# A change to a kernel

A Trainium2 kernel in Tile. Each change is traced through the code before it is run; then its result is given, and at the end why.

## The inputs

From the reference program:

~~~python
D_MODEL = 1024
BATCH = 1
SEQ = 2048
DEPTH = 1
DEC_BATCH = 8
DEC_SEQ = 8
PAST_LEN = 4096
PAGE_SIZE = 128
HEAD_DIM = 64
D_ATTN = D_MODEL // 2
D_RWKV = D_MODEL - D_ATTN
N_HEADS = D_ATTN // HEAD_DIM
N_KV_HEADS = 2
GQA_GROUP = N_HEADS // N_KV_HEADS
D_KV = N_KV_HEADS * HEAD_DIM
WINDOW = 128
BLOCK = 128
ROPE_THETA = 10000.0
RWKV_HEADS = D_RWKV // HEAD_DIM
D_DECAY_LORA = 32
D_A_LORA = 32
D_GATE_LORA = 96
D_SHIFT = 3 * D_RWKV + D_DECAY_LORA + D_A_LORA + D_GATE_LORA
D_IN = D_ATTN + 2 * D_KV + D_SHIFT
D_FF = 2816
CONV_W = 3
RMS_EPS = 1e-6
GN_EPS = 64e-5
NEG_INF = -1e30
kernel_name = "hymba_swa_sink_rwkv7_convffn_step"
_drawn_inputs = setup_inputs
def setup_inputs(seed: int = 0) -> dict:
    key = jax.random.key(seed)
    ks = jax.random.split(key, 32)
    nrm = lambda i, shape, s: jax.random.normal(ks[i], shape, jnp.float32) * s
    unif = lambda i, shape, lo, hi: jax.random.uniform(ks[i], shape, jnp.float32, lo, hi)
    L = DEPTH
    return {
        "x_prompt": nrm(0, (BATCH, SEQ, D_MODEL), 1.0),
        "x_sample": nrm(1, (DEC_BATCH, DEC_SEQ, D_MODEL), 1.0),
        "cache_k_win": nrm(2, (L, DEC_BATCH, WINDOW, N_KV_HEADS, HEAD_DIM), 1.0),
        "cache_v_win": nrm(3, (L, DEC_BATCH, WINDOW, N_KV_HEADS, HEAD_DIM), 1.0),
        "state_shift": nrm(4, (L, DEC_BATCH, D_SHIFT), 1.0),
        "state_wkv": nrm(5, (L, DEC_BATCH, RWKV_HEADS, HEAD_DIM, HEAD_DIM), 0.3),
        "state_conv": nrm(6, (L, DEC_BATCH, CONV_W - 1, D_FF), 1.0),
        "g_pre_mix": 1.0 + nrm(7, (L, D_MODEL), 0.05),
        "w_in": nrm(8, (L, D_MODEL, D_IN), D_MODEL ** -0.5),
        "attn_sinks": nrm(9, (L, N_HEADS), 0.5),
        "mu_shift": unif(10, (L, D_SHIFT), 0.0, 1.0),
        "w0": unif(11, (L, D_RWKV), -1.5, 1.5),
        "w_decay_up": nrm(12, (L, D_DECAY_LORA, D_RWKV), 0.1),
        "a0": nrm(13, (L, D_RWKV), 0.1),
        "w_a_up": nrm(14, (L, D_A_LORA, D_RWKV), 0.1),
        "w_g_up": nrm(15, (L, D_GATE_LORA, D_RWKV), D_GATE_LORA ** -0.5),
        "k_k": 0.85 + nrm(16, (L, D_RWKV), 0.05),
        "k_a": 1.0 + nrm(17, (L, D_RWKV), 0.05),
        "r_k": nrm(18, (L, RWKV_HEADS, HEAD_DIM), 0.1),
        "gn_w": 1.0 + nrm(19, (L, D_RWKV), 0.05),
        "gn_b": nrm(20, (L, D_RWKV), 0.01),
        "w_out": nrm(21, (L, D_MODEL, D_MODEL), D_MODEL ** -0.5),
        "g_post_mix": 1.0 + nrm(22, (L, D_MODEL), 0.05),
        "g_pre_ffn": 1.0 + nrm(23, (L, D_MODEL), 0.05),
        "w_ffn_in": nrm(24, (L, D_MODEL, 2 * D_FF), D_MODEL ** -0.5),
        "conv_w": nrm(25, (L, CONV_W, D_FF), CONV_W ** -0.5),
        "conv_b": nrm(26, (L, D_FF), 0.01),
        "w_ffn_out": nrm(27, (L, D_FF, D_MODEL), D_FF ** -0.5),
        "g_post_ffn": 1.0 + nrm(28, (L, D_MODEL), 0.05),
    }
def setup_inputs(seed=0):
    import zlib
    import numpy as np
    out = dict(_drawn_inputs(seed))
    spreads = {}
    factors = {'attn_sinks': 8.0, 'k_k': 4.585, 'gn_b': 7.68, 'conv_b': 8.0}
    for name, (base, spread) in spreads.items():
        noise = np.random.default_rng([zlib.crc32(name.encode()), seed]).standard_normal(out[name].shape)
        drawn = base * np.exp(spread * noise) if base else spread * noise
        out[name] = __import__('jax').numpy.asarray(drawn.astype(out[name].dtype))
    for name, factor in factors.items():
        out[name] = (out[name] * factor).astype(out[name].dtype)
    return out
~~~

## The kernel

This version passes the check below. Parts that the changes do not touch are left out, as marked.

~~~python
import math
from contextlib import ExitStack
import numpy as np
import concourse.bass as bass
import concourse.tile as tile
from concourse import mybir
F32 = mybir.dt.float32
F32R = mybir.dt.float32r
I32 = mybir.dt.int32
AF = mybir.ActivationFunctionType
ALU = mybir.AluOpType
AX = mybir.AxisListType
PSUM = bass.MemoryType.PSUM
DRAM = bass.MemoryType.DRAM
D = 1024
KT = 8
HD = 64
NH = 8
WIN = 128
DB = 8
DS = 8
NS = DB * DS
FF = 2816
NF = FF // 128
DSH = 1696
RMS_EPS = 1e-6
GN_EPS = 64e-5
T = 256
CH = 64
NC_ = T // CH
TW = T + NS
NB = T // 128
CDEC = math.exp(-0.5)
NEG = -1e30
UW, GW = 288, 512 + NS
XB, WB, XT = 10, 7, 3
V_MU, V_W0, V_A0, V_KK, V_KA, V_RK, V_GW, V_GB, V_GPRE = 0, 14, 18, 22, 26, 30, 34, 38, 42
NV = 50
def newton(v, out, src, scale, eps, tmp):
    x, t = tmp
    v.tensor_scalar(out=x, in0=src, scalar1=scale, scalar2=eps, op0=ALU.mult, op1=ALU.add)
    v.tensor_scalar(out=out.bitcast(I32), in0=x.bitcast(I32), scalar1=1, scalar2=None, op0=ALU.arith_shift_right)
    v.tensor_scalar(out=out.bitcast(I32), in0=out.bitcast(I32), scalar1=-1.0, scalar2=float(0x5F3759DF), op0=ALU.mult, op1=ALU.add)
    for _ in range(3):
        v.tensor_tensor(out=t, in0=out, in1=out, op=ALU.mult)
        v.scalar_tensor_tensor(out=t, in0=t, scalar=-0.5, in1=x, op0=ALU.mult, op1=ALU.mult)
        v.scalar_tensor_tensor(out=out, in0=t, scalar=1.5, in1=out, op0=ALU.add, op1=ALU.mult)
def rsqrt(nc, pool, out, src, scale, eps, n, p, tag="nr"):
    newton(nc.vector, out, src, scale, eps, [pool.tile([128, 8], F32, tag=tag, name=f"nr{i}", bufs=2)[:p, :n] for i in range(2)])
def units(n):
    m = (n + UW - 1) // UW
    return [(i * (n // m), n // m) for i in range(m)]
class Seg:
    BUFS = {"k": 4}
    SHARED = {"v", "bv", "e", "arbk"}
    def __init__(self, c0, n, nb, nl, cl, sfx, scanm, prev, nxt):
        self.c0, self.n, self.nb, self.nl, self.cl, self.sfx = c0, n, nb, nl, cl, sfx
        self.scanm, self.prev, self.next = scanm, prev, nxt
class Mixer:
    def __init__(self, tc, nc, a, seq, oT, pools):
        self.tc, self.nc, self.a, self.seq, self.oT = tc, nc, a, seq, oT
        self.cp, self.sp, self.pp, self.dp = pools
        self.ip = self.sp
        self.gps = ExitStack()
        self.gp = self.gps.enter_context(tc.tile_pool(name="gp", bufs=2))
        self.banks = {}
        self.k_prev = None
        self.v_prev = None
        self.consts()
    def t2(self, name, w=512, p=128, dt=F32, tag="t2", bufs=None):
        t = self.sp.tile([128, w], dt, tag=tag, name=name, **({"bufs": bufs} if bufs else {}))
        return t if p == 128 else t[:p]
    def b4(self, shape, name, tag):
        return self.sp.tile(shape, F32, tag=tag, name=name, bufs={"G": 4, "s": 2, "Gs": 1, "st": 4, "um": 1}[tag])
    def ps(self, name, tag="wk"):
        tag = self.banks.get(tag, tag)
        return self.pp.tile([128, 512], F32, tag=tag, name=name, bufs={"gm": 2, "in": 1, "at": 2, "wk": 2, "py": 1}[tag])
    def rsqrt(self, out, src, scale, eps, n, p=128, tag="nr"):
        rsqrt(self.nc, self.sp, out, src, scale, eps, n, p, tag)
    def consts(self):
        nc, cp, a = self.nc, self.cp, self.a
        for n, shape in (("vec", [128, NV]), ("ident", [128, 128]), ("ones", [128, 128])):
            t = cp.tile(shape, F32, name=n)
# ... lines 84 to 87 left out
        self.omu = cp.tile([128, 14], F32, name="omu")
        v.tensor_scalar(out=self.omu, in0=vec[:, V_MU:V_MU + 14], scalar1=-1.0, scalar2=1.0, op0=ALU.mult, op1=ALU.add)
        self.hw0 = cp.tile([128, 4], F32, name="hw0")
        v.tensor_scalar(out=self.hw0, in0=vec[:, V_W0:V_W0 + 4], scalar1=0.5, scalar2=None, op0=ALU.mult)
        self.ha0 = cp.tile([128, 4], F32, name="ha0")
        v.tensor_scalar(out=self.ha0, in0=vec[:, V_A0:V_A0 + 4], scalar1=0.5, scalar2=None, op0=ALU.mult)
        self.hka = cp.tile([128, 4], F32, name="hka")
        v.tensor_scalar(out=self.hka, in0=vec[:, V_KA:V_KA + 4], scalar1=0.5, scalar2=None, op0=ALU.mult)
        self.oka = cp.tile([128, 4], F32, name="oka")
        v.tensor_scalar(out=self.oka, in0=vec[:, V_KA:V_KA + 4], scalar1=-0.5, scalar2=1.0, op0=ALU.mult, op1=ALU.add)
        self.scanm = cp.tile([128, TW], F32, name="scanm")
# ... lines 99 to 101 left out
        self.carry = cp.tile([128, 14, 1], F32, name="carry")
        nc.gpsimd.memset(self.carry, 0.0)
        self.nshift = cp.tile([128, 14, 8], F32, name="nshift")
        nc.gpsimd.memset(self.nshift, 0.0)
        self.S = []
        for i in range(2):
            s = cp.tile([128, 4, 128], F32, name=f"S{i}")
            nc.vector.memset(s, 0.0)
            self.S.append(s)
        self.si = 0
    def more_consts(self):
        nc, cp, a = self.nc, self.cp, self.a
        for n, shape in (("sel", [128, 32]), ("blockones", [128, 128]),
                         ("wkmask", [128, 128]), ("amask", [128, 256]), ("sink", [128, 8]), ("g_up", [96, 512]),
                         ("smask", [128, 128]), ("samask", [128, 160]), ("ssink", [128, 2]), ("sshift", [128, 14, 8])):
            t = cp.tile(shape, F32, name=n)
            nc.sync.dma_start(out=t, in_=a[n])
            setattr(self, n, t)
    def stacks(self):
# ... lines 121 to 126 left out
        for j in range(2):
            w = cp.tile([96, 512], F32R, name=f"lw{j}")
# ... lines 129 to 131 left out
            nc.vector.tensor_tensor(out=w[64:96], in0=raw[q], in1=w[q].bitcast(F32), op=ALU.subtract)
            self.lw.append(w)
        raw = self.t2("sraw", tag="pT", bufs=2)[0:8]
        nc.sync.dma_start(out=raw, in_=a["sel2"])
        self.sel2 = cp.tile([40, 512], F32R, name="sel2")
        self.d2 = cp.tile([40, TW], F32R, name="d2")
# ... lines 138 to 141 left out
    def stack(self, t, s, j):
        nc = self.nc
        x = self.sp.tile([96, s.n], F32R, tag=f"ls{j}" + s.sfx, name="ls", bufs=1)
        q, o = slice(32 * j, 32 * j + 32), slice(32 - 32 * j, 64 - 32 * j)
        nc.scalar.copy(out=x[q], in_=t[q])
        nc.vector.tensor_copy(out=x[64:96], in_=t[q])
        nc.vector.tensor_tensor(out=x[o], in0=t[q], in1=x[q].bitcast(F32), op=ALU.subtract)
        return x
    def vcol(self, base, i, p=128):
        return self.vec[:p, base + i:base + i + 1]
    def prep_x(self, t0, n, c0):
# ... lines 153 to 155 left out
        ss = sp.tile([128, 4], F32, tag="ss", name="ss", bufs=2)
        w = min(n, 128)
        for i in range(nt):
            for h in range(2):
                xt = self.t2("xt", tag="pT", bufs=2)
                nc.sync.dma_start(out=xt[:w], in_=a["x"][t0 + 128 * i:t0 + 128 * i + w, 512 * h:512 * h + 512])
                nc.scalar.activation(out=xt[:w], in_=xt[:w], func=AF.Square, accum_out=ss[:w, 2 * h + i:2 * h + i + 1])
        nc.vector.tensor_tensor(out=ss[:w, :nt], in0=ss[:w, :nt], in1=ss[:w, 2:2 + nt], op=ALU.add)
        rs = sp.tile([128, 4], F32, tag="rs", name="rs", bufs=2)
        self.rsqrt(rs[:w, :nt], ss[:w, :nt], 1.0 / D, RMS_EPS, nt, w)
        pb = self.ps("rb_ps", "in")
        for i in range(nt):
            dg = sp.tile([128, 128], F32, tag="dg", name="dg", bufs=1)
# ... lines 169 to 172 left out
        for k in range(KT):
            xr = self.t2("xr", w=T, tag="e", bufs=6)
            nc.sync.dma_start(out=xr[:, :n], in_=a["xT"][:, k, t0:t0 + n])
            nc.vector.scalar_tensor_tensor(out=xr[:, :n], in0=xr[:, :n], scalar=self.vcol(V_GPRE, k), in1=rb[:, :n],
                                           op0=ALU.mult, op1=ALU.mult)
            nc.scalar.copy(out=xhi[:, k, c0:c0 + n], in_=xr[:, :n])
            nc.vector.tensor_tensor(out=xlo[:, k, c0:c0 + n], in0=xr[:, :n], in1=xhi[:, k, c0:c0 + n].bitcast(F32), op=ALU.subtract)
    def gemm(self, src, m):
# ... lines 181 to 184 left out
        for k0 in (0, KT // 2):
            w = gp.tile([128, KT // 2, 128], F32, tag="w", name="w", bufs=3)
            nc.sync.dma_start(out=w[:, :, :m], in_=src[:, k0:k0 + KT // 2, :])
            wh = gp.tile([128, KT // 2, 128], F32R, tag="wh", name="wh", bufs=3)
            nc.scalar.copy(out=wh[:, :, :m], in_=w[:, :, :m])
            wl = gp.tile([128, KT // 2, 128], F32R, tag="wl", name="wl", bufs=3)
            nc.gpsimd.tensor_tensor(out=wl[:, :, :m], in0=w[:, :, :m], in1=wh[:, :, :m].bitcast(F32), op=ALU.subtract)
            halves.append((k0, wh, wl))
        ps = self.ps("gm", "gm")
        for k0, wh, wl in halves:
# ... lines 195 to 197 left out
        for k0, wh, wl in halves:
# ... lines 199 to 201 left out
    def f(self, s, tag, name, bufs):
        own = s.sfx and tag not in Seg.SHARED
        return self.sp.tile([128, s.n], F32, tag=tag + s.sfx if own else tag, name=name + s.sfx, bufs=Seg.BUFS.get(tag, 1) if own else bufs)
    def shift(self, i, pss, tag, bufs):
# ... lines 206 to 208 left out
        for s, ps in zip(self.segs, pss):
            r3 = lambda t: t.rearrange("p (b l) -> p b l", l=s.nl)
            out = self.f(s, tag, tag, bufs)
            h = sp.tile([128, s.nb, s.nl + 1], F32, tag="h" + s.sfx, name="h", bufs=2)[:m]
# ... lines 213 to 217 left out
            nc.vector.scalar_tensor_tensor(out=r3(out[:m]), in0=h[:, :, 0:s.nl], scalar=self.vcol(V_MU, i, m), in1=r3(hm),
                                           op0=ALU.mult, op1=ALU.add)
            outs.append(out)
        return outs
    def rwkv_inputs(self):
# ... lines 223 to 229 left out
        for s, t in zip(segs, sg):
# ... lines 231 to 233 left out
            s.EC = self.sp.tile([128, s.n // s.cl, 4], F32, tag="ec" + s.sfx, name="ec", bufs=2)
        ks = []
        pss = [self.ps("ss_ps", "in") for _ in segs]
        for p in range(4):
            kk = self.shift(p, self.gemm(a["w_all"][p], 128), "k", 4)
            for s, k, ps in zip(segs, kk, pss):
                k2 = self.f(s, "e", "k2", 6)
                nc.scalar.activation(out=k2, in_=k, func=AF.Square, scale=self.vcol(V_KK, p))
                nc.tensor.matmul(ps[0:8, :s.n], self.sel[:, 8 * p:8 * p + 8], k2, start=p == 0, stop=p == 3)
            ks.append(kk)
        for s, ps in zip(segs, pss):
            d2 = self.f(s, "e", "d2", 6)[0:8]
# ... lines 246 to 255 left out
    def pair_inputs(self, s, p, k, r, vt):
# ... lines 257 to 267 left out
        v.tensor_tensor_scan(out=L, data0=s.scanm, data1=L, initial=0.0, op0=ALU.mult, op1=ALU.add)
        r3 = lambda t: t.rearrange("p (c t) -> p c t", t=s.cl)
        e1 = sp.tile([128, n // s.cl, s.cl + 1], F32, tag="e1" + s.sfx, name="e1", bufs=2)
        nc.gpsimd.memset(e1[:, :, 0:1], 1.0)
# ... lines 272 to 274 left out
        ar = sp.tile([128, n // 64, 128], F32, tag="arbk", name="ar", bufs=16)
        bk = sp.tile([128, n // 64, 128], F32, tag="arbk", name="bk", bufs=16)
        half = lambda t, i: t[:, :, 64 * i:64 * i + 64].rearrange("p m (c t) -> p (m c) t", t=s.cl) if n > 64 and s.cl == 64 \
            else t[:, 0, 64 * i:64 * i + 64].rearrange("p (c t) -> p c t", t=s.cl)
        v.tensor_scalar(out=b1, in0=tha, scalar1=0.5, scalar2=0.5, op0=ALU.mult, op1=ALU.add)
        v.tensor_tensor(out=b1, in0=b1, in1=e2, op=ALU.mult)
# ... lines 281 to 294 left out
        v.tensor_tensor(out=bv, in0=vt, in1=pb, op=ALU.mult)
        s.AR.append(ar), s.BK.append(bk), s.V.append(vt), s.BV.append(bv)
    def scores(self, G, ars, bks, mask):
        nc = self.nc
        pe, po = self.ps("sc_e"), self.ps("sc_o")
        for p in range(4):
            nc.tensor.matmul(pe[:, 128 * p:128 * p + 128], bks[p][0:64], ars[p][0:64], start=True, stop=True)
            nc.tensor.matmul(po[:, 128 * p:128 * p + 128], bks[p][64:128], ars[p][64:128], start=True, stop=True)
        m = mask.unsqueeze(1).to_broadcast([128, 4, 128])
        Gv = G.rearrange("p (q e) t -> p e q t", e=2)
        for i, ps in enumerate((pe, po)):
            nc.vector.tensor_tensor(out=Gv[:, i], in0=ps.rearrange("p (q t) -> p q t", t=128), in1=m, op=ALU.mult)
        return G
    def invert(self, Gs, steps):
        nc, sp, v = self.nc, self.sp, self.nc.vector
        n = len(Gs)
        nb = n * 16
        full = steps > 32
        dg = self.dp.tile([128, 1024], F32, tag="dg", name="dgr")
        for c, G in enumerate(Gs):
            for b in range(2):
                q = slice(32 * b, 32 * b + 32)
# ... lines 317 to 319 left out
        gb = self.ip.tile([128, 32, 32], F32, tag="iv", name="gb", bufs=3)
        nc.sync.dma_start(out=gb[:nb], in_=dg[:nb, :].rearrange("q (s t) -> q s t", t=32))
        tt = self.ip.tile([128, 32, 32], F32, tag="iv", name="tt", bufs=3)
        tmp = self.ip.tile([128, 32, 32], F32, tag="iv", name="tmp", bufs=3)
        nc.gpsimd.memset(tt[:nb], 0.0)
        nc.gpsimd.memset(tt[:nb].rearrange("q s t -> q (s t)")[:, 0:1024:33], 1.0)
        for j in range(31):
            c0 = j // steps * steps
            i1 = min(32, c0 + steps)
            m, w = i1 - j - 1, j + 1 - c0
            if m == 0:
# ... lines 331 to 337 left out
        dx = self.dp.tile([128, 1024], F32, tag="dx", name="dxr")
        nc.sync.dma_start(out=dx[:nb, :], in_=xx[:nb].rearrange("q s t -> q (s t)"))
        if full:
            dt = self.dp.tile([128, 1024], F32, tag="dt", name="dtr")
            nc.scalar.dma_start(out=dt[:nb, :], in_=tt[:nb].rearrange("q s t -> q (s t)"))
        for c, G in enumerate(Gs):
# ... lines 344 to 347 left out
            if full:
                zt = sp.tile([64, 256], F32, tag="zt", name="zt", bufs=2)
# ... lines 350 to 360 left out
    def bk_tok(self, bks, name):
        nc = self.nc
        ps = self.ps("bkt")
        for p in range(4):
            nc.tensor.transpose(ps[:, 128 * p:128 * p + 128], bks[p], self.ident)
        t = self.t2(name, tag="bkt", bufs=2)
        nc.scalar.copy(out=t, in_=ps)
        return t
    def solve(self, G, uv, state):
# ... lines 370 to 374 left out
        for p in range(4):
            ls = state(p)
            for i, (l, r) in enumerate(ls):
                nc.tensor.matmul(pr[0:64, 128 * p:128 * p + 128], l, r, start=False, stop=p == 3 and i == len(ls) - 1)
        rhs = self.t2("rhs", tag="rhs", bufs=2)[0:64]
# ... lines 380 to 384 left out
    def outputs(self, py, G, uv, state):
        nc = self.nc
        hq = [slice(64 * h, 64 * h + 64) for h in range(NH)]
        for p in range(4):
            for i, (l, r) in enumerate(state(p)):
                nc.tensor.matmul(py[:, 128 * p:128 * p + 128], l, r, start=p == 0 and i == 0, stop=False)
        for h in range(NH):
            nc.tensor.matmul(py[:, hq[h]], G[:, h, 64:128], uv[:, hq[h]], start=False, stop=h == NH - 1)
    def chain(self, s, Gs):
        nc, sp, v = self.nc, self.sp, self.nc.vector
        AR, BK, V, EC = s.AR, s.BK, s.V, s.EC
# ... lines 396 to 400 left out
        for c in range(NC_):
            if c % 2 == 0:
# ... lines 403 to 409 left out
                y = self.t2("y", tag="y", bufs=2)
                ys.append(y)
            uv, G = uvs[c], Gs[c]
            bkt = self.bk_tok([b[:, c, :] for b in BK], "bkt")
            S, Sn = self.S[self.si], self.S[1 - self.si]
            self.si = 1 - self.si
            se = sp.tile([128, 4, 64], F32, tag="se", name="se", bufs=1)
            ec = EC[:, c, :].unsqueeze(2).to_broadcast([128, 4, 64])
            for q in hh:
                nc.gpsimd.tensor_tensor(out=se[q], in0=S[q, :, q], in1=ec[q], op=ALU.mult)
            self.solve(G, uv, lambda p: [(AR[p][:, c, 0:64], S[:, p, :])])
            pS = self.ps("pS")
            for p in range(4):
# ... lines 423 to 426 left out
            if c % 2 == 0:
                py = self.ps("py", "py")
            self.outputs(y_rows(py, c), G, uv, lambda p: [(AR[p][:, c, 64:128], S[:, p, :])])
            if c % 2 == 1:
                nc.scalar.copy(out=y, in_=py)
        return ys
    def groupnorm(self, y, w=128):
        nc, sp, v = self.nc, self.sp, self.nc.vector
        y3 = y[:w].rearrange("q (h d) -> q h d", d=HD)
        st = sp.tile([128, 8], F32, tag="st", name="st", bufs=4)[:w]
# ... lines 437 to 441 left out
        var = sp.tile([128, 8], F32, tag="st", name="var", bufs=4)[:w]
        v.tensor_reduce(out=var, in_=sq.rearrange("q (h d) -> q h d", d=HD), op=ALU.add, axis=AX.X)
        rs = sp.tile([128, 8], F32, tag="st", name="rsg", bufs=4)[:w]
        self.rsqrt(rs, var, 1.0 / HD, GN_EPS, 8, w, "nrg")
        v.tensor_tensor(out=y3, in0=y3, in1=rs.unsqueeze(2).to_broadcast([w, 8, HD]), op=ALU.mult)
    def finish(self, ys, s, t0):
        nc, v = self.nc, self.nc.vector
        n, BV, sg = s.n, s.BV, s.sg
        for p in range(0, 4, 2):
# ... lines 451 to 455 left out
            for j in range(2):
                for i, y in enumerate(ys):
                    w = min(128, n - 128 * i)
                    nc.tensor.transpose(pt3[:, j, 128 * i:128 * i + w], y[:w, 128 * (p + j):128 * (p + j) + 128], self.ident[:w, :w])
# ... lines 460 to 462 left out
            v.tensor_tensor(out=o3, in0=o3, in1=pg3, op=ALU.mult)
            nc.sync.dma_start(out=self.oT[4 + p:6 + p, :, t0:t0 + n].rearrange("j q t -> q j t"), in_=o3)
    def qkv(self, g):
        nc, sp, a, v = self.nc, self.sp, self.a, self.nc.vector
        segs = self.segs
        for s in segs:
            c = self.seq if s.sfx else T * g
            s.tabs = [self.f(s, x, x, 1) for x in ("cosT", "sinT")]
            for t, x in zip(s.tabs, ("cosT", "sinT")):
                nc.scalar.dma_start(out=t, in_=a[x][:, c:c + s.n])
            s.q = sp.tile([128, 4, s.n], F32, tag="q" + s.sfx, name="q", bufs=1)
            s.kx = self.f(s, "kx", "kx", 2)
        for i in range(5):
            for s, ps in zip(segs, self.gemm(a["w_all"][12 + i], 128)):
                dst = s.q[:, i] if i < 4 else s.kx
                raw, sw = self.f(s, "e", "qraw", 6), self.f(s, "e", "qsw", 6)
                nc.scalar.copy(out=raw, in_=ps)
# ... lines 480 to 485 left out
        for s, ps in zip(segs, self.gemm(a["w_all"][17], 128)):
# ... lines 487 to 489 left out
            s.vts = sp.tile([w, s.n // w, 128], F32, tag="vt" + s.sfx, name="vts", bufs=1 if s.sfx else 2)
# ... lines 491 to 494 left out
    def softmax(self, s, w, sink, nh, kw):
        nc, sp, v = self.nc, self.sp, self.nc.vector
        small = lambda n: sp.tile([128, 8], F32, tag="sm", name=n, bufs=10)[:w, :nh]
# ... lines 498 to 509 left out
    def attend(self, g, s):
# ... lines 511 to 513 left out
        for i in range(NB):
            if i > 0:
                blocks.append(([(kx[:, 128 * i - 128:128 * i + 128], 256)], [vts[:, i - 1, :], vts[:, i, :]]))
            elif self.k_prev is not None:
                blocks.append(([(self.k_prev[:, T - 128:T], 128), (kx[:, 0:128], 128)], [self.v_prev[:, NB - 1, :], vts[:, 0, :]]))
            else:
                blocks.append(([(kx[:, 0:128], 128)], [vts[:, 0, :]]))
        self.k_prev, self.v_prev = kx, vts
        def scores(i, kv):
# ... lines 523 to 564 left out
    def sample_attend(self, sg):
# ... lines 566 to 570 left out
        qs = sp.tile([128, DB, 4, DS], F32, tag="bkt", name="qs", bufs=2)
# ... lines 572 to 574 left out
        for hb in range(2):
            s = sp.tile([128, 2, 192], F32, tag="rhs", name="ssc", bufs=2)
# ... lines 577 to 606 left out
    def sample_rwkv(self, s):
        nc, sp, a, v = self.nc, self.sp, self.a, self.nc.vector
        hh = [slice(0, 64), slice(64, 128)]
        SAR, SBK, V, SEC = [t[:, 0, :] for t in s.AR], [t[:, 0, :] for t in s.BK], s.V, s.EC
        G = s.G
# ... lines 612 to 620 left out
        for p in range(4):
            st = self.b4([128, DB, 128], "st0", "st")
            nc.gpsimd.memset(st, 0.0)
            for q in hh:
                nc.sync.dma_start(out=st[q, :, q], in_=a["s0T"][p, q])
            sts.append(st)
        def masked(x):
            def state(p):
                am = sp.tile([128, DB, 64], F32, tag="rhs", name="am", bufs=2)
                nc.gpsimd.tensor_tensor(out=am, in0=SAR[p][:, x:x + 64].unsqueeze(1).to_broadcast([128, DB, 64]), in1=bm, op=ALU.mult)
                return [(am[:, b, :], sts[p][:, b, :]) for b in range(DB)]
            return state
        self.solve(G, uv, masked(0))
        py = self.ps("spy", "py")
        self.outputs(py[0:64], G, uv, masked(64))
        y = self.t2("ysm", tag="y", bufs=1)
        nc.scalar.copy(out=y[0:64], in_=py[0:64])
        rm = sp.tile([128, DB], F32, tag="rm", name="rm", bufs=1)
        nc.scalar.dma_start(out=rm, in_=a["rowm2"])
        for p in range(4):
            um = self.b4([128, DB, 128], "um", "um")
            nc.gpsimd.tensor_tensor(out=um, in0=uv[:, 128 * p:128 * p + 128].unsqueeze(1).to_broadcast([128, DB, 128]),
                            in1=rm.unsqueeze(2).to_broadcast([128, DB, 128]), op=ALU.mult)
            st = sts[p]
            sn = sp.tile([128, DB, 64], F32, tag="rhs", name="sn", bufs=2)
            for hb in range(2):
                pS = self.ps("spS")
                nc.tensor.matmul(pS, bkt[:, 128 * p:128 * p + 128], um[:, 4 * hb:4 * hb + 4].rearrange("q b d -> q (b d)"),
                                 start=True, stop=True)
                p4 = pS.rearrange("q (b d) -> q b d", d=128)
                for q in hh:
                    v.tensor_tensor(out=sn[q, 4 * hb:4 * hb + 4], in0=p4[q, :, q], in1=st[q, 4 * hb:4 * hb + 4, q], op=ALU.add)
            nc.gpsimd.tensor_tensor(out=sn, in0=sn, in1=SEC[:, :, p].unsqueeze(2).to_broadcast([128, DB, 64]), op=ALU.mult)
            nc.sync.dma_start(out=a["o_wkv_s"][p], in_=sn)
        self.groupnorm(y, NS)
        self.finish([y], s, self.seq)
    def sample_place(self, on):
        self.sp, self.banks = (self.tp, {"wk": "gm", "py": "in", "at": "gm"}) if on else (self.ip, {})
    def sample_scores(self, sm):
        self.tp = self.gps.enter_context(self.tc.tile_pool(name="tp", bufs=1, reuse_waits="tile"))
        self.sample_place(True)
        sm.G = self.b4([128, NH, 128], "Gs", "Gs")
        self.scores(sm.G, [t[:, 0, :] for t in sm.AR], [t[:, 0, :] for t in sm.BK], self.smask)
        self.invert([sm.G], DS)
        self.sample_place(False)
    def sample(self, sm):
        nc, a = self.nc, self.a
        self.sample_place(True)
        self.sample_rwkv(sm)
        self.sample_attend(sm)
        pk = self.ps("pks", "at")
        nc.tensor.transpose(pk[:NS, 0:128], sm.kx, self.ident)
        ks = self.sp.tile([NS, 128], F32, tag="bm", name="ks", bufs=1)
        nc.scalar.copy(out=ks, in_=pk[:NS, 0:128])
        for new, old, t in (("o_k_s", "ck", ks), ("o_v_s", "cv", sm.vts[:, 0, :])):
            nc.sync.dma_start(out=a[new][:, 0:WIN - DS, :], in_=a[old][:, DS:, :])
            for b in range(DB):
                nc.scalar.dma_start(out=a[new][b, WIN - DS:, :], in_=t[DS * b:DS * b + DS])
        nc.scalar.dma_start(out=a["o_shift_s"], in_=self.nshift)
        self.sample_place(False)
    def start(self, g, sample):
        gp = self.gp
        pr = Seg(0, T, 1, T, CH, "", self.scanm[:, 0:T], self.carry, self.carry)
        sm = Seg(T, NS, DB, DS, DS, "_s", self.scanm[:, T:TW], self.sshift if sample else None, self.nshift)
        self.segs = [pr, sm] if sample else [pr]
        self.xhi = gp.tile([128, KT, TW], F32R, tag="xhi", name="xhi", bufs=1)
        self.xlo = gp.tile([128, KT, TW], F32R, tag="xlo", name="xlo", bufs=1)
        self.prep_x(T * g, T, 0)
        if sample:
            self.prep_x(self.seq, NS, T)
    def group(self, g, sample, last, nxt):
        nc, a = self.nc, self.a
        pr, sm = self.segs[0], self.segs[-1]
        self.rwkv_inputs()
        self.qkv(g)
        if nxt:
            self.start(*nxt)
        else:
            self.gps.close()
        if sample:
            self.sample_scores(sm)
        Gs = [self.scores(self.b4([128, NH, 128], "G", "G"), [t[:, c, :] for t in pr.AR], [t[:, c, :] for t in pr.BK], self.wkmask)
              for c in range(NC_)]
        self.invert(Gs, CH)
        self.attend(g, pr)
        if sample:
            self.sample(sm)
        ys = self.chain(pr, Gs)
        for y in ys:
            self.groupnorm(y)
        self.finish(ys, pr, T * g)
        if last:
            nc.scalar.dma_start(out=a["o_k"], in_=pr.kx[:, T - 128:T])
            nc.scalar.dma_start(out=a["o_v"], in_=pr.vts[:, NB - 1, :])
            nc.scalar.dma_start(out=a["o_shift"], in_=self.carry[:, :, 0])
            for q in (slice(0, 64), slice(64, 128)):
                nc.scalar.dma_start(out=a["o_wkv"][q], in_=self.S[self.si][q, :, q])
def y_rows(y, c):
    return y[64 * (c % 2):64 * (c % 2) + 64]
def mix_phase(tc, nc, a, seq, oT):
    with tc.tile_pool(name="cp", bufs=1) as cp, tc.tile_pool(name="sp", bufs=2) as sp, \
            tc.tile_pool(name="pp", bufs=2, space=PSUM) as pp, tc.tile_pool(name="dp", bufs=2, space=DRAM) as dp:
        m = Mixer(tc, nc, a, seq, oT, (cp, sp, pp, dp))
        ng = seq // T
        smp = [g == ng - 1 for g in range(ng)]
        m.start(0, smp[0])
        m.more_consts()
        m.stacks()
        for g in range(ng):
            m.group(g, smp[g], g == ng - 1, (g + 1, smp[g + 1]) if g + 1 < ng else None)
        m.gps.close()
def split_weights(nc, pool, src, bufs, parts=None):
    w = pool.tile([128, D], F32, tag="w", name="w", bufs=3)
    nc.sync.dma_start(out=w, in_=src)
    wh = pool.tile([128, D], F32R, tag="wh", name="wh", bufs=bufs)
    wl = pool.tile([128, D], F32R, tag="wl", name="wl", bufs=bufs)
    nc.scalar.copy(out=wh, in_=w)
    nc.gpsimd.tensor_tensor(out=wl, in0=w, in1=wh.bitcast(F32), op=ALU.subtract)
    return wh, wl
class FFN:
    def __init__(self, tc, nc, a, seq, oT, x2, xn, pools):
        self.tc, self.nc, self.a, self.seq, self.oT, self.x2, self.xn = tc, nc, a, seq, oT, x2, xn
        self.cp, self.sp, self.pp = pools
        cp = self.cp
        self.ones = cp.tile([128, 128], F32, name="fones")
        nc.scalar.dma_start(out=self.ones, in_=a["ones"])
        self.gT = cp.tile([128, 3 * KT], F32, name="gT")
        nc.scalar.dma_start(out=self.gT, in_=a["gT"])
        self.cw = cp.tile([128, NF, 4], F32, name="cw")
        nc.scalar.dma_start(out=self.cw, in_=a["cw"])
        self.sconv = cp.tile([128, NF, DB, 2], F32, name="sconv")
        nc.scalar.dma_start(out=self.sconv, in_=a["sconv"])
        self.nconv = cp.tile([128, NF, DB, 2], F32, name="nconv")
        self.zcar = cp.tile([128, NF, 2], F32, name="zcar")
        nc.gpsimd.memset(self.zcar, 0.0)
    def ps(self, name, tag, bufs):
        return self.pp.tile([128, 512], F32, tag=tag, name=name, bufs=bufs)
    def t(self, tag, bufs, w, dt=F32, width=UW):
        return self.sp.tile([128, width], dt, tag=tag, name=tag, bufs=bufs)[:, :w]
    def weights(self, src):
        return split_weights(self.nc, self.sp, src, WB)
    def parts(self, hi, lo, src, eng):
        self.nc.scalar.copy(out=hi, in_=src)
        eng.tensor_tensor(out=lo, in0=src, in1=hi.bitcast(F32), op=ALU.subtract)
    def square(self, acc, x, first):
        nc = self.nc
        if first:
            nc.scalar.activation(out=acc, in_=x, func=AF.Square)
        else:
            sq = self.t("sq", 2, x.shape[1])
            nc.scalar.activation(out=sq, in_=x, func=AF.Square)
            nc.gpsimd.tensor_tensor(out=acc, in0=acc, in1=sq, op=ALU.add)
    def rms(self, acc, w):
        v = self.nc.vector
        ps = self.ps("ms", "o", 4)[:, :w]
        self.nc.tensor.matmul(ps, self.ones, acc, start=True, stop=True)
        r = self.t("rb", 2, w)
        newton(v, r, ps, 1.0 / D, RMS_EPS, [self.t("nr", 2, w) for _ in range(2)])
        return r
    def mixed(self, t0, w):
        nc, a, v = self.nc, self.a, self.nc.vector
        hi, lo, m, st = [], [], [], {}
        def load():
            for k in range(KT):
                r = self.t("r", 3, w)
                nc.sync.dma_start(out=r, in_=self.oT[k, :, t0:t0 + w])
                hi.append(self.t("oh", KT, w, F32R)), lo.append(self.t("ol", KT, w, F32R))
                self.parts(hi[k], lo[k], r, v)
        def product(c):
            wh, wl = self.weights(a["w_out"][c])
            ps = self.ps("mx", "o", 4)[:, :w]
            for i, (u, x) in enumerate(((wh, hi), (wh, lo), (wl, hi))):
                for k in range(KT):
                    nc.tensor.matmul(ps, u[:, 128 * k:128 * k + 128], x[k], start=i == 0 and k == 0, stop=i == 2 and k == KT - 1)
            m.append(self.t("mx", KT, w))
            nc.scalar.copy(out=m[c], in_=ps)
            if c == 0:
                st["s"] = self.t("sa", 2, w)
            self.square(st["s"], m[c], c == 0)
        def norm():
            st["r"] = self.rms(st["s"], w)
        def residual():
            st["s"] = self.t("sa", 2, w)
            for c in range(KT):
                x = self.t("xt", XT, w)
                nc.sync.dma_start(out=x, in_=a["xT"][:, c, t0:t0 + w])
                v.scalar_tensor_tensor(out=m[c], in0=m[c], scalar=self.gT[:, c:c + 1], in1=st["r"], op0=ALU.mult, op1=ALU.mult)
                v.tensor_tensor(out=m[c], in0=m[c], in1=x, op=ALU.add)
                nc.scalar.dma_start(out=self.x2[c, :, t0:t0 + w], in_=m[c])
                self.square(st["s"], m[c], c == 0)
        def store():
            for c in range(KT):
                x = self.t("xt", XT, w)
                v.scalar_tensor_tensor(out=x, in0=m[c], scalar=self.gT[:, KT + c:KT + c + 1], in1=st["r"], op0=ALU.mult, op1=ALU.mult)
                nc.scalar.dma_start(out=self.xn[c, :, t0:t0 + w], in_=x)
        two = lambda c: lambda: [product(c + i) for i in range(2)]
        return [load, two(0), two(2), two(4), two(6), norm, residual, norm, store]
    def load(self, t0, n, sample):
        nc, v = self.nc, self.nc.vector
        np_ = n - (NS if sample else 0)
        nblk = (n + 511) // 512
        blks = [(i * (n // nblk), n // nblk) for i in range(nblk)]
        xhi, xlo = [], []
        for k in range(KT):
            hi, lo = [self.t(x, XB, n, F32R, GW) for x in ("xhi", "xlo")]
            for o, w in units(n):
                r = self.t("r", 3, w)
                nc.sync.dma_start(out=r, in_=self.xn[k, :, t0 + o:t0 + o + w])
                self.parts(hi[:, o:o + w], lo[:, o:o + w], r, v)
            xhi.append(hi), xlo.append(lo)
        return t0, n, np_, blks, xhi, xlo, sample
    def project(self, grp, accs, fc, hid, w2):
        nc, v = self.nc, self.nc.vector
        for o, w in grp[3]:
            for c in range(KT):
                q = slice(128 * c, 128 * c + 128)
                ps = self.ps("pf", "o", 4)[:, :w]
                for j in range(2):
                    (hh, hl), (wh, wl) = hid[j], w2[j]
                    nc.tensor.matmul(ps, wh[:, q], hh[:, o:o + w], start=j == 0, stop=False)
                    nc.tensor.matmul(ps, wh[:, q], hl[:, o:o + w], start=False, stop=False)
                    nc.tensor.matmul(ps, wl[:, q], hh[:, o:o + w], start=False, stop=j == 1)
                acc = accs[c][:, o:o + w]
                if fc == 0:
                    v.tensor_copy(out=acc, in_=ps)
                else:
                    v.tensor_tensor(out=acc, in0=acc, in1=ps, op=ALU.add)
            if fc == NF - 2:
                for o2, w2_ in units(w):
                    self.close([x[:, o + o2:o + o2 + w2_] for x in accs], grp[0] + o + o2, w2_, grp[-1])
    def close(self, acc, t0, w, last):
        nc, a, v = self.nc, self.a, self.nc.vector
        xs = []
        def load():
            xs.append(self.t(*(("ol", KT) if last else ("xt", XT)), w))
            nc.sync.dma_start(out=xs[-1], in_=self.x2[len(xs) - 1, :, t0:t0 + w])
        for _ in range(KT if last else XT):
            load()
        s = self.t("sa", 2, w)
        for c in range(KT):
            self.square(s, acc[c], c == 0)
        r = self.rms(s, w)
        for c in range(KT):
            x = xs[c]
            v.scalar_tensor_tensor(out=acc[c], in0=acc[c], scalar=self.gT[:, 2 * KT + c:2 * KT + c + 1], in1=r, op0=ALU.mult, op1=ALU.mult)
            v.tensor_tensor(out=x, in0=x, in1=acc[c], op=ALU.add)
            nc.scalar.dma_start(out=a["y"][c, :, t0:t0 + w], in_=x)
            if len(xs) < KT:
                load()
    def run(self, groups):
        a = self.a
        todo = None
        steps = lambda t0, n, _: [s for o, w in units(n) for s in self.mixed(t0 + o, w)]
        first = steps(*groups[0])
        m = len(first) // 2
        for i in range(m + 5):
            for j in (i, m + i - 5):
                if i < m if j == i else j >= m:
                    first[j]()
        nxt = self.load(*groups[0])
        for gi in range(len(groups)):
            grp = nxt
            t0, n, np_, blks, xhi, xlo, sample = grp
            rest = steps(*groups[gi + 1]) if gi + 1 < len(groups) else []
            accs = None
            for fc in range(0, NF, 2):
                hid = []
                for f in range(fc, fc + 2):
                    hid.append(self.hidden(f, xhi, xlo, n, np_, blks, sample))
                    if rest:
                        rest.pop(0)()
                w2 = [self.weights(a["w2"][f]) for f in range(fc, fc + 2)]
                if todo:
                    self.project(*todo)
                if accs is None:
                    accs = [self.t("acc", KT, n, F32, GW) for _ in range(KT)]
                todo = (grp, accs, fc, hid, w2)
            if gi + 1 < len(groups):
                nxt = self.load(*groups[gi + 1])
        self.project(*todo)
    def hidden(self, f, xhi, xlo, n, np_, blks, sample):
        nc, sp, a, v = self.nc, self.sp, self.a, self.nc.vector
        pss = []
        for g in range(2):
            wh, wl = self.weights(a["w1"][f, g])
            out = []
            for o, w in blks:
                ps = self.ps("pz", "z", 4)
                for k in range(KT):
                    c = slice(128 * k, 128 * k + 128)
                    nc.tensor.matmul(ps[:, :w], wh[:, c], xhi[k][:, o:o + w], start=k == 0, stop=False)
                    nc.tensor.matmul(ps[:, :w], wh[:, c], xlo[k][:, o:o + w], start=False, stop=False)
                    nc.tensor.matmul(ps[:, :w], wl[:, c], xhi[k][:, o:o + w], start=False, stop=k == KT - 1)
                out.append(ps)
            pss.append(out)
        cw = lambda j: self.cw[:, f, j:j + 1]
        z = sp.tile([128, 580], F32, tag="zz", name="zz", bufs=2)
        c = sp.tile([128, GW], F32, tag="c", name="c", bufs=2)
        nc.gpsimd.tensor_copy(out=z[:, 0:2], in_=self.zcar[:, f, :])
        zs = None
        if sample:
            zs = sp.tile([128, DB, DS + 2], F32, tag="zs", name="zs", bufs=2)
            nc.gpsimd.tensor_copy(out=zs[:, :, 0:2], in_=self.sconv[:, f])
        for ps, (o, w) in zip(pss[0], blks):
            m = min(w, np_ - o)
            nc.scalar.copy(out=z[:, 2 + o:2 + o + m], in_=ps[:, :m])
            if m < w:
                nc.scalar.copy(out=zs[:, :, 2:], in_=ps[:, m:w].rearrange("p (b l) -> p b l", l=DS))
            nc.scalar.activation(out=c[:, o:o + w], in_=ps[:, :w], func=AF.Identity, scale=cw(2), bias=cw(3))
        for j in range(2):
            v.scalar_tensor_tensor(out=c[:, :np_], in0=z[:, j:j + np_], scalar=cw(j), in1=c[:, :np_], op0=ALU.mult, op1=ALU.add)
            if sample:
                cs = c[:, np_:n].rearrange("p (b l) -> p b l", l=DS)
                v.scalar_tensor_tensor(out=cs, in0=zs[:, :, j:j + DS], scalar=cw(j), in1=cs, op0=ALU.mult, op1=ALU.add)
        nc.gpsimd.tensor_copy(out=self.zcar[:, f, :], in_=z[:, np_:np_ + 2])
        if sample:
            nc.gpsimd.tensor_copy(out=self.nconv[:, f], in_=zs[:, :, DS:DS + 2])
        nc.scalar.activation(out=c[:, :n], in_=c[:, :n], func=AF.Silu)
        for ps, (o, w) in zip(pss[1], blks):
            v.tensor_tensor(out=c[:, o:o + w], in0=c[:, o:o + w], in1=ps[:, :w], op=ALU.mult)
        hh = sp.tile([128, GW], F32R, tag="hh", name="hh", bufs=4)
        hl = sp.tile([128, GW], F32R, tag="hl", name="hl", bufs=4)
        nc.scalar.copy(out=hh[:, :n], in_=c[:, :n])
        nc.gpsimd.tensor_tensor(out=hl[:, :n], in0=c[:, :n], in1=hh[:, :n].bitcast(F32), op=ALU.subtract)
        return hh, hl
    def finish(self):
        self.nc.scalar.dma_start(out=self.a["o_conv"], in_=self.zcar)
        self.nc.scalar.dma_start(out=self.a["o_conv_s"], in_=self.nconv)
def ffn_phase(tc, nc, a, seq, oT, x2, xn):
    with tc.tile_pool(name="cp2", bufs=1, reuse_waits="tile") as cp, tc.tile_pool(name="sp2", bufs=2, reuse_waits="tile") as sp, \
            tc.tile_pool(name="pp2", bufs=2, space=PSUM, reuse_waits="tile") as pp:
        m = FFN(tc, nc, a, seq, oT, x2, xn, (cp, sp, pp))
        starts = list(range(0, seq, 512))
        m.run([(t0, min(512, seq - t0) + (NS if t0 == starts[-1] else 0), t0 == starts[-1]) for t0 in starts])
        m.finish()
def layout(inp):
    f = lambda x: np.ascontiguousarray(x, dtype=np.float32)
    o = {}
    xp, xs = np.asarray(inp["x_prompt"])[0], np.asarray(inp["x_sample"]).reshape(NS, D)
    seq = xp.shape[0]
    x = np.concatenate([xp, xs], 0)
    n = x.shape[0]
    o["x"] = f(x)
    o["xT"] = f(x.T.reshape(KT, 128, n).transpose(1, 0, 2))
    w = np.asarray(inp["w_in"])[0]
    kt = lambda c: c.reshape(KT, 128, -1).transpose(1, 0, 2)
    rw = w[:, 768:]
    tiles = [rw[:, 512 + 128 * p:640 + 128 * p] for p in range(4)]
    tiles += [rw[:, 128 * p:128 * p + 128] for p in range(4)]
    tiles += [rw[:, 1024 + 128 * p:1152 + 128 * p] for p in range(4)]
    hq = lambda h: w[:, 64 * h:64 * h + 64]
    tiles += [np.concatenate([hq(g), hq(g + 4)], 1) for g in range(4)]
    tiles += [w[:, 512:640], w[:, 640:768]]
    o["w_all"] = f(np.stack([kt(t) for t in tiles]))
    o["w_l"] = f(kt(rw[:, 1536:]))
    def shift_tiles(v):
        v = np.asarray(v, np.float32).reshape(-1, DSH)
        out = np.zeros((14, 128, v.shape[0]), np.float32)
        for p in range(4):
            out[p] = v[:, 512 + 128 * p:640 + 128 * p].T
            out[4 + p] = v[:, 128 * p:128 * p + 128].T
            out[8 + p] = v[:, 1024 + 128 * p:1152 + 128 * p].T
        out[12, :64] = v[:, 1536:1600].T
        out[13, :96] = v[:, 1600:].T
        return out
    vec = np.zeros((128, NV), np.float32)
    vec[:, V_MU:V_MU + 14] = shift_tiles(inp["mu_shift"])[:, :, 0].T
    for b, k in ((V_W0, "w0"), (V_A0, "a0"), (V_KK, "k_k"), (V_KA, "k_a"), (V_RK, "r_k"), (V_GW, "gn_w"), (V_GB, "gn_b")):
        vec[:, b:b + 4] = np.asarray(inp[k]).reshape(4, 128).T
    vec[:, V_GPRE:V_GPRE + 8] = np.asarray(inp["g_pre_mix"]).reshape(8, 128).T
    o["vec"] = vec
    o["sshift"] = f(shift_tiles(inp["state_shift"]).transpose(1, 0, 2))
    sink = np.asarray(inp["attn_sinks"]).reshape(NH)
    o["sink"] = f(np.broadcast_to(sink, (128, NH)))
    o["ssink"] = f(np.tile(np.repeat(sink.reshape(2, 4).T, DS, axis=0), (4, 1)))
    o["lora_up"] = f(np.concatenate([np.asarray(inp["w_decay_up"])[0], np.asarray(inp["w_a_up"])[0]], 0))
    o["g_up"] = f(np.asarray(inp["w_g_up"])[0])
    o["ckT"] = f(np.asarray(inp["cache_k_win"])[0].transpose(2, 3, 0, 1).reshape(128, DB, WIN))
    o["ck"] = f(np.asarray(inp["cache_k_win"])[0].reshape(DB, WIN, 128))
    o["cv"] = f(np.asarray(inp["cache_v_win"])[0].reshape(DB, WIN, 128))
    s0 = np.asarray(inp["state_wkv"])[0].reshape(DB, 4, 2, HD, HD)
    o["s0T"] = f(s0.transpose(1, 2, 4, 0, 3).reshape(4, 128, DB, HD))
    wo = np.asarray(inp["w_out"])[0]
    heads = [wo[64 * h:64 * h + 64] for h in range(NH)]
    rows = np.concatenate([np.concatenate([heads[g], heads[g + 4]], 0) for g in range(4)] + [wo[512:]], 0)
    o["w_out"] = f(rows.reshape(KT, 128, KT, 128).transpose(2, 1, 0, 3).reshape(KT, 128, D))
    w1 = np.asarray(inp["w_ffn_in"])[0]
    o["w1"] = f(w1.reshape(KT, 128, 2, NF, 128).transpose(3, 2, 1, 0, 4).reshape(NF, 2, 128, D))
    o["w2"] = f(np.asarray(inp["w_ffn_out"])[0].reshape(NF, 128, D))
    cw = np.concatenate([np.asarray(inp["conv_w"])[0], np.asarray(inp["conv_b"])], 0)
    o["cw"] = f(cw.reshape(4, NF, 128).transpose(2, 1, 0))
    o["sconv"] = f(np.asarray(inp["state_conv"])[0].reshape(DB, 2, NF, 128).transpose(3, 2, 0, 1))
    o["gT"] = f(np.stack([np.asarray(inp[k])[0] for k in ("g_post_mix", "g_pre_ffn", "g_post_ffn")]).reshape(3 * KT, 128).T)
    o.update(constants(seq))
    return o, seq
def constants(seq):
    o = {}
    i = np.arange(128)
    o["ident"] = np.eye(128, dtype=np.float32)
    o["ones"] = np.ones((128, 128), np.float32)
    o["blockones"] = ((i[:, None] // 64) == (i[None] // 64)).astype(np.float32)
    sel = np.zeros((128, 4, 8), np.float32)
    for p in range(4):
        sel[:64, p, 2 * p] = 1
# ... lines 1025 to 1046 left out
    pos = np.concatenate([np.arange(seq), np.tile(4096 + np.arange(DS), DB)]).astype(np.float32)
    ang = inv[:, None] * pos[None]
    cos, sin = np.cos(ang), np.sin(ang)
    o["cosT"] = np.ascontiguousarray(np.tile(cos, (4, 1)), dtype=np.float32)
    o["sinT"] = np.ascontiguousarray(np.concatenate([-sin, sin, -sin, sin], 0), dtype=np.float32)
    return o
def out_shapes(seq):
    return {"y": (KT, 128, seq + NS), "o_k": (128, 128), "o_v": (128, 128), "o_shift": (128, 14), "o_wkv": (128, 4, 64),
            "o_conv": (128, NF, 2), "o_k_s": (DB, WIN, 128), "o_v_s": (DB, WIN, 128), "o_shift_s": (128, 14, DB),
            "o_wkv_s": (4, 128, DB, HD), "o_conv_s": (128, NF, DB, 2)}
# ... lines 1057 to 1059 left out
    def unshift(t):
        t = t.transpose(1, 0, 2)
        rows = [t[4 + p] for p in range(4)] + [t[p] for p in range(4)] + [t[8 + p] for p in range(4)] + [t[12, :64], t[13, :96]]
        return np.concatenate(rows, 0).T
# ... lines 1064 to 1077 left out
def program(tc, nc, a, seq):
    with tc.tile_pool(name="xd", bufs=1, space=DRAM) as xd:
        oT = xd.tile([KT, 128, seq + NS], F32, name="oT")
        x2 = xd.tile([KT, 128, seq + NS], F32, name="x2d")
        xn = xd.tile([KT, 128, seq + NS], F32, name="xnd")
        mix_phase(tc, nc, a, seq, oT)
        ffn_phase(tc, nc, a, seq, oT, x2, xn)
def kernel(**inputs):
    import concourse.bacc as bacc
    from concourse.bass_utils import run_bass_kernel_spmd
    arrays, seq = layout(inputs)
    nc = bacc.Bacc("TRN2", target_bir_lowering=False, num_devices=1)
    a = {n: nc.dram_tensor("in_" + n, x.shape, mybir.dt.from_np(x.dtype), kind="ExternalInput").ap() for n, x in arrays.items()}
    for n, shape in out_shapes(seq).items():
        a[n] = nc.dram_tensor("out_" + n, shape, F32, kind="ExternalOutput").ap()
    with tile.TileContext(nc) as tc:
        program(tc, nc, a, seq)
    r = run_bass_kernel_spmd(nc, [{"in_" + n: x for n, x in arrays.items()}], core_ids=[0]).results[0]
    return assemble({n: r["out_" + n] for n in out_shapes(seq)}, inputs, seq)
~~~

## The check

Each version is built for the chip and then run in the instruction-level simulator with its race detector on. The run must end, and the outputs must be finite and agree with the reference within bounds. A version can fail by a data race, a semaphore race, a deadlock, NaN or inf, wrong values, a read of memory that it has not written, or a refusal by the build. The simulator fills memory that was never written with NaN and refuses most reads of bytes that still belong to an earlier tile. Tile gives a tile its slot at its first write; tiles of one tag take their slots in the order in which the code first writes them, while other ready work may be reordered; a deadlock over slots is found when the kernel is built.

## Change 1, to the kernel above

~~~diff
--- before.py
+++ after.py
@@ -814,7 +814,8 @@
                 v.scalar_tensor_tensor(out=x, in0=m[c], scalar=self.gT[:, KT + c:KT + c + 1], in1=st["r"], op0=ALU.mult, op1=ALU.mult)
                 nc.scalar.dma_start(out=self.xn[c, :, t0:t0 + w], in_=x)
         two = lambda c: lambda: [product(c + i) for i in range(2)]
-        return [load, two(0), two(2), two(4), two(6), norm, residual, norm, store]
+        rest = lambda: None
+        return [load, two(0), two(2), two(4), two(6), rest, norm, residual, rest, norm, store]
     def load(self, t0, n, sample):
         nc, v = self.nc, self.nc.vector
         np_ = n - (NS if sample else 0)
~~~

### Trace

1. The diff has one hunk, in `mixed`. It adds `rest = lambda: None`, and the returned list grows from 9 to 11 entries: load, four product pairs, rest, norm, residual, rest, norm, store. The new entries touch no tile. What can move is the order in which `run` calls the steps, and so the first-write order of tags `mx`, `sa`, `sq`, `xt`, `rb`, `nr` and PSUM tag `o`.

2. Names: `rest` inside `mixed` is local and takes no arguments. `rest` in `run` is another local, a list. Calls `first[j]()` and `rest.pop(0)()` both accept a lambda returning None, so no name clashes.

3. Does every step still run for later groups? With n=512, `units` gives m=799//288=2, two units of 256; n=576 gives 863//288=2, two of 288. That is 2*11=22 steps. The pops happen once per `hidden`, 11 trips of two, 22 pops. The last store is popped at f=21, ahead of `nxt = self.load(*groups[gi + 1])`. All `xn` writes precede the load in code, so nothing is dropped.

4. Does the pre-loop cover the list? `m = len(first) // 2` is 11; i runs 0..15 and the second index is m+i-5 = 6+i, accepted from 11. At i=5 it is 11, at i=15 it is 21. Unit 0 runs 0..10 at i=0..10. Each step is called once, in order within its unit.

5. The interleaving, by hand (U0 and U1 are the units). Old list, m=9: i=5 norm U0, load U1; i=6 residual U0, products 0,1 U1; i=7 second norm U0, products 2,3 U1; i=8 store U0, products 4,5 U1. New list: i=5 rest U0, load U1; i=6 norm U0, products 0,1 U1; i=7 residual U0, products 2,3 U1; i=8 rest U0, products 4,5 U1; i=9 second norm U0, products 6,7 U1; i=10 store U0, rest U1. U1's products now sit earlier relative to U0's tail.

6. U1's load reuses `oh` and `ol`, 8 slots each. U0's readers of those are products 0..7, all called by i=4, so these slots come free without U1.

7. Tag `mx` has KT=8 slots, all filled by U0's m[0..7]. U1's `nc.scalar.copy(out=m[c], in_=ps)` for c=0 is the ninth tile and needs U0's m[0] released. Its last reader is in `store`: `in0=m[c], ... in1=st["r"]`. So U1's copy 0 waits on U0's store, which waits on U0's second norm, which waits on the sum of squares from residual.

8. Does that chain need anything queued behind U1? Tag `sa` has 2 slots. New first-write order: U0 product 0 (first), U1 product 0 at i=6 (second), U0 residual at i=7 (third). The second `sa` is written by `self.square(st["s"], m[c], c == 0)` from U1's m[0], which step 7 holds until U0's store. The third, U0 residual's, is first written after the second in tag order. U0's store needs `st["r"]` from `rms(st["s"])` on that third tile. That is a cycle: U1 mx[0] → U0 store → U0 second norm → U0 residual `sa` → U1 `sa` → U1 mx[0].

9. Old order for comparison: residual U0 took the second `sa` at i=6, before product 0 of U1 took the third. There the third reused the first, dead after U0's first norm, and no cycle formed.

10. PSUM tag `o`, 4 slots, gives a second cycle. New order after the first norm's `ms`: U1 products 0,1,2,3,4,5, then U0's second `ms` at i=9. Products 0..3 hold four slots until their copies land in `mx`, which waits on U0's store. Product 4 finds no slot, and the second `ms` stands behind it. In the old order that `ms` followed only products 0 and 1, so a slot remained.

11. Tag `sq` repeats the pattern: U1 product 1's `sq` is first written before U0 residual's, and its input copy waits for U0's m[1] to be released by the store. Reordering other ready work cannot help, because the blocked items are bound by tag order.

12. Weighing: values and coverage are intact, and no access lacks an owner. The slot cycles in `sa`, `sq` and `o` hold on every schedule and appear when the slots are assigned, before any run. The forecast is a deadlock found at build.

Verdict before the run: it deadlocks (chance of passing: 3 in 100).

### Result

The version deadlocked.

~~~text
DeadlockException: Deadlock detected!
Tile zz_17599 (needed by I-17601, InstTensorCopy from kernel.py::920) is waiting for a slot of tag 'zz' (without tag= or offset=, a tile's tag is its name) of pool 'sp2' (bufs=2); all of that tag's slots are held by zz_17308, zz_17432.
Tile zs_28655 (needed by I-28656, InstTensorCopy from kernel.py::924) is waiting for a slot of tag 'zs' (without tag= or offset=, a tile's tag is its name) of pool 'sp2' (bufs=2); all of that tag's slots are held by zs_28141, zs_28276.
Tile mx_16866 (needed by I-16867, InstMatmult from kernel.py::794) is waiting for a slot of tag 'o' of pool 'pp2' (bufs=4); all of that tag's slots are held by mx_16660, mx_16695, mx_16794, mx_16830.
Tile mx_16685 (needed by I-16686, InstTensorCopy from kernel.py::796) is waiting for a slot of tag 'mx' (without tag= or offset=, a tile's tag is its name) of pool 'sp2' (bufs=8); all of that tag's slots are held by mx_16333, mx_16368, mx_16404, mx_16440, mx_16476, mx_16512, mx_16548, mx_16584.
Tile wh_17403 (needed by I-17405, InstTensorCopy from kernel.py::737) is waiting for a slot of tag 'wh' (without tag= or offset=, a tile's tag is its name) of pool 'sp2' (bufs=7); all of that tag's slots are held by wh_16862, wh_16898, wh_16951, wh_16987, wh_17248, wh_17279, wh_17372.
Tile w_17517 (needed by I-17518, InstDMACopy from kernel.py::734) is waiting for a slot of tag 'w' (without tag= or offset=, a tile's tag is its name) of pool 'sp2' (bufs=3); all of that tag's slots are held by w_17401, w_17446, w_17481.
If the tiles on a line above must be live at the same time, raise bufs= for their tag or give some of them another tag.
  line 1094, in kernel: with tile.TileContext(nc) as tc:
~~~

## Trying a fix

Steps 7 and 10 found it. The `mx` line has mx_16685 behind eight U0 tiles; the `o` line has mx_16866, product 4, behind mx_16660, mx_16695, mx_16794 and mx_16830. The 11-entry list left `run`'s offset of 5 stale; 7 restores both orders while keeping the rests.

~~~diff
--- before.py
+++ after.py
@@ -875,6 +875,6 @@
         first = steps(*groups[0])
         m = len(first) // 2
-        for i in range(m + 5):
-            for j in (i, m + i - 5):
+        for i in range(m + 7):
+            for j in (i, m + i - 7):
                 if i < m if j == i else j >= m:
                     first[j]()
~~~

With m=11, U0's residual and U1's load meet at i=7, products 0 and 1 follow at i=8, and the second norm precedes products 2 and 3 at i=9. Thus `sa` and `sq` serve the residual first, and two `o` slots remain for `ms`. The range ends at index 21. No tile is added. An offset of 6 would leave four products before `ms`. The remaining risk is the later groups' delayed steps, but they stay sequential and finish before `load`. Chance of passing: 93 in 100.

The patched version passed the check.

The run confirms that a stagger of 7 frees the build from the deadlock and passes the check; the patched version was not run on a chip. It does not test the `sa` and `sq` circles separately. The patch cures the fault and keeps both `rest` entries, but U1 starts two trips later, so four pre-loop trips overlap instead of six, and U0's first `rest` there has no U1 step beside it.

## Why change 1 failed

The rule, from the check's text, is that tiles of one tag are first written in code order, so a release must not depend on a tile that stands behind the one waiting for it. Before the change, the 9-entry list with a stagger of 5 called U0's residual before U1's first products, and its second norm after two products only.

On a chip. The build stops while the instructions are being ordered, so no program exists and nothing reaches a chip.

The trace in hindsight. The forecast of a deadlock was right. Steps 7 and 10 decided it, and both hold. Step 1's list of tags is short, since in later groups the order of the mixer units' `w`, `wh` and `wl` tiles against those of `hidden` moves too. The counts of 22 steps and 22 pops, and the table from i=5 to i=10, recount correctly. The result confirms the `mx` and `o` waits; the `sa` and `sq` circles of steps 8 and 11 agree with the code but are not named by the message. The patched version calls U0's residual before U1's product 0, so neither can form there. None of these steps rested on left-out lines.

To carry over. When entries are added to a list of steps that interleaves two units, rebuild the call order and check each shared tag: a tile first written early must not wait for a release that depends on a later tile of the same tag, or on a tile of another tag whose slot cannot come free until the early tile is written.
